# A change to a kernel

A Trainium2 kernel in Tile. Each change is traced through the code before it is run; then its result is given, and at the end why.

## The inputs

From the reference program:

~~~python
D_MODEL = 1024
BATCH = 1
SEQ = 256
DEPTH = 1
D_RNN = 1024
RNN_BLOCKS = 16
RNN_BW = D_RNN // RNN_BLOCKS
CONV_W = 4
LRU_C = 8.0
N_HEADS = 16
N_KV = 4
HEAD_DIM = 64
GROUP = N_HEADS // N_KV
WINDOW = 128
BLOCK_Q = 128
Q_DIM = N_HEADS * HEAD_DIM
KV_DIM = N_KV * HEAD_DIM
N_EXPERTS = 32
TOP_K = 4
D_FF = 1024
SWIGLU_LIMIT = 7.0
SWIGLU_ALPHA = 1.702
MOE_BLOCK = 128
EPS = 1e-6
SPLITS = (D_RNN, D_RNN, Q_DIM, KV_DIM, KV_DIM, D_MODEL, D_MODEL)
D_IN = sum(SPLITS)
kernel_name = "hybrid_rglru_swa_sink_moe_block"
_drawn_inputs = setup_inputs
def setup_inputs(seed: int = 0) -> dict:
    key = jax.random.key(seed)
    ks = jax.random.split(key, 24)
    f32 = jnp.float32
    L = DEPTH
    def nrm(k, shape, scale):
        return jax.random.normal(k, shape, f32) * scale
    def gain(k, shape):
        return 1.0 + 0.05 * jax.random.normal(k, shape, f32)
    u = jax.random.uniform(ks[12], (L, D_RNN), f32, 0.9, 0.999)
    sig = u ** (1.0 / LRU_C)
    rg_lambda = jnp.log(sig) - jnp.log1p(-sig)
    return {
        "x": nrm(ks[0], (BATCH, SEQ, D_MODEL), 1.0),
        "c": nrm(ks[1], (BATCH, D_MODEL), 1.0),
        "w_ada": nrm(ks[2], (L, D_MODEL, 6 * D_MODEL), 0.5 * D_MODEL ** -0.5),
        "b_ada": nrm(ks[3], (L, 6 * D_MODEL), 0.02),
        "norm_pre_mix": gain(ks[4], (L, D_MODEL)),
        "norm_post_mix": gain(ks[5], (L, D_MODEL)),
        "norm_pre_ffn": gain(ks[6], (L, D_MODEL)),
        "norm_post_ffn": gain(ks[7], (L, D_MODEL)),
        "w_in": nrm(ks[8], (L, D_MODEL, D_IN), D_MODEL ** -0.5),
        "b_in": nrm(ks[9], (L, D_IN), 0.02),
        "conv_w": nrm(ks[10], (L, CONV_W, D_RNN), CONV_W ** -0.5),
        "conv_b": nrm(ks[11], (L, D_RNN), 0.02),
        "rg_w_a": nrm(ks[13], (L, RNN_BLOCKS, RNN_BW, RNN_BW), RNN_BW ** -0.5),
        "rg_b_a": nrm(ks[14], (L, D_RNN), 0.02),
        "rg_w_x": nrm(ks[15], (L, RNN_BLOCKS, RNN_BW, RNN_BW), RNN_BW ** -0.5),
        "rg_b_x": nrm(ks[16], (L, D_RNN), 0.02),
        "rg_lambda": rg_lambda,
        "attn_sinks": nrm(ks[17], (L, N_HEADS), 0.5),
        "w_o_rnn": nrm(ks[18], (L, D_RNN, D_MODEL), D_RNN ** -0.5),
        "w_o_attn": nrm(ks[19], (L, Q_DIM, D_MODEL), Q_DIM ** -0.5),
        "w_out": nrm(ks[20], (L, D_MODEL, D_MODEL), D_MODEL ** -0.5),
        "router_w": nrm(ks[21], (L, D_MODEL, N_EXPERTS), D_MODEL ** -0.5),
        "router_b": nrm(ks[22], (L, N_EXPERTS), 0.01),
        "moe_w1": nrm(jax.random.fold_in(ks[23], 0), (L, N_EXPERTS, D_MODEL, 2 * D_FF), D_MODEL ** -0.5),
        "moe_b1": nrm(jax.random.fold_in(ks[23], 1), (L, N_EXPERTS, 2 * D_FF), 0.02),
        "moe_w2": nrm(jax.random.fold_in(ks[23], 2), (L, N_EXPERTS, D_FF, D_MODEL), D_FF ** -0.5),
        "moe_b2": nrm(jax.random.fold_in(ks[23], 3), (L, N_EXPERTS, D_MODEL), 0.02),
    }
def setup_inputs(seed=0):
    import zlib
    import numpy as np
    out = dict(_drawn_inputs(seed))
    spreads = {}
    factors = {'norm_post_ffn': 4.123,
     'rg_b_a': 8.0,
     'rg_b_x': 8.0,
     'attn_sinks': 4.331,
     'router_b': 3.359,
     'moe_b1': 8.0,
     'moe_b2': 8.0}
    for name, (base, spread) in spreads.items():
        noise = np.random.default_rng([zlib.crc32(name.encode()), seed]).standard_normal(out[name].shape)
        drawn = base * np.exp(spread * noise) if base else spread * noise
        out[name] = __import__('jax').numpy.asarray(drawn.astype(out[name].dtype))
    for name, factor in factors.items():
        out[name] = (out[name] * factor).astype(out[name].dtype)
    return out
~~~

## The kernel

This version passes the check below. Parts that the changes do not touch are left out, as marked.

~~~python
import math
from contextlib import ExitStack
import concourse.bass as bass
import concourse.tile as tile
from concourse import mybir
from concourse._compat import with_exitstack
F32 = mybir.dt.float32
F32R = mybir.dt.float32r
I32 = mybir.dt.int32
AF = mybir.ActivationFunctionType
OP = mybir.AluOpType
AX = mybir.AxisListType
ENG = mybir.EngineType
P = 128
D = 1024
S = 256
KC = D // P
# ... lines 18 to 31 stand in the diff
BIG = 3.0e38
VEC = {}
_o = 0
for _n, _w in (("b_ada", 48), ("n_pre_mix", 8), ("n_post_mix", 8), ("n_pre_ffn", 8), ("n_post_ffn", 8),
               ("b_xr", 8), ("b_gr", 8), ("b_q", 8), ("b_k", 2), ("b_ga_r", 8), ("b_ga_a", 8),
               ("cw0", 8), ("cw1", 8), ("cw2", 8), ("cw3", 8), ("cb", 8), ("rba", 8), ("rbx", 8), ("lam", 8)):
    VEC[_n] = (_o, _w)
    _o += _w
NVEC = _o
ROWS = {"v": (0, 256), "sink": (256, 16), "rb": (272, 32)}
NROW = 304
@with_exitstack
def tile_hybrid_block(ctx: ExitStack, tc: tile.TileContext, x_in, c, vecs, rows, w_ada, w_g1, w_qk, w_v, w_gate,
                      w_bd, w_or, w_oa, w_o, w_router, w1, b1, w2, b2, out):
    nc = tc.nc
    consts = ctx.enter_context(tc.tile_pool(name="consts", bufs=1))
    big = ctx.enter_context(tc.tile_pool(name="big", bufs=1))
    ring = ctx.enter_context(tc.tile_pool(name="ring", bufs=RING))
    sm = ctx.enter_context(tc.tile_pool(name="sm", bufs=2))
    psum = ctx.enter_context(tc.tile_pool(name="psum", bufs=1, space=bass.MemoryType.PSUM))
    before_experts = ExitStack()
    tmp = before_experts.enter_context(tc.tile_pool(name="tmp", bufs=5))
    ctx.enter_context(tc.manual_schedule())
    def wtile(src, shape, queue=nc.sync):
        t = ring.tile([P] + list(shape), F32, name="w", tag="w")
        queue.dma_start(out=t, in_=src)
        return t
    def rtile(shape, name):
        return ring.tile([P] + list(shape), F32, name=name, tag="w")
    def t2(shape=(512,), parts=P, name="t2"):
        return tmp.tile([parts] + list(shape), F32, name=name, tag="t2")
    def bank(tag, shape=(512,), parts=P):
        return psum.tile([parts] + list(shape), F32, name="bank_" + tag, tag=tag, bufs={"p": 3, "a": 5}[tag])
    x = big.tile([P, 2, D], F32, name="x", tag="x")
    cs = rtile((2, D), "cs")
    cb, sc_ = cs[:, 0], cs[:, 1]
    nc.sync.dma_start(out=cb, in_=bass.AP(tensor=c.tensor, offset=c.offset, ap=[[0, P], [1, D]]))
    for t in range(2):
        nc.sync.dma_start(out=x[:, t], in_=x_in[:, t])
    wada = [ring.tile([P, 2, D], F32, name="w", tag="w")]
    for n in range(2):
        nc.sync.dma_start(out=wada[0][:, n], in_=w_ada[0, :, n])
    vec = tmp.tile([P, NVEC], F32, name="vec", bufs=1)
    nc.scalar.dma_start(out=vec, in_=vecs)
    def v(name, j=None):
        o, w = VEC[name]
        return vec[:, o:o + w] if j is None else vec[:, o + j:o + j + 1]
    small = consts.tile([P, 8], F32, name="small")
# ... lines 80 to 83 left out
    b = bank("p")
    for _ in range(WARM):
        nc.tensor.matmul(b, zero[:, :P], zero, start=True, stop=True)
    diff = t2((P,), name="diff")
    nc.gpsimd.iota(diff, pattern=[[1, P]], base=0, channel_multiplier=-1, allow_small_or_imprecise_dtypes=True)
    ident = consts.tile([P, P], F32, name="ident")
    nc.vector.tensor_scalar(ident, diff, 0.0, None, op0=OP.is_equal)
    iota = consts.tile([P, S], F32, name="iota")
    nc.gpsimd.iota(iota, pattern=[[1, S]], base=0, channel_multiplier=0, allow_small_or_imprecise_dtypes=True)
    nd = t2((P + S,), name="nd")
    nd0, nd1 = nd[:, :P], nd[:, P:]
    nc.gpsimd.iota(nd0, pattern=[[1, P]], base=0, channel_multiplier=-1, allow_small_or_imprecise_dtypes=True)
    nc.gpsimd.affine_select(out=nd0, in_=nd0, pattern=[[-1, P]], compare_op=OP.is_ge, fill=NEG, base=0,
                            channel_multiplier=1)
    nc.gpsimd.iota(nd1, pattern=[[1, S]], base=-P, channel_multiplier=-1, allow_small_or_imprecise_dtypes=True)
    nc.gpsimd.affine_select(out=nd1, in_=nd1, pattern=[[-1, S]], compare_op=OP.is_ge, fill=NEG, base=P,
                            channel_multiplier=1)
    nc.gpsimd.affine_select(out=nd1, in_=nd1, pattern=[[1, S]], compare_op=OP.is_ge, fill=NEG, base=-1,
                            channel_multiplier=-1)
# ... lines 103 to 109 left out
    nc.vector.scalar_tensor_tensor(junk[:, 1], x[:, 1], 1.0, x[:, 1], op0=OP.mult, op1=OP.mult,
                                   accum_out=ssq[:, 1:2])
    def ada_dot(wt, n, j):
        nc.vector.scalar_tensor_tensor(wt[:, n], wt[:, n], 1.0, sc_, op0=OP.mult, op1=OP.mult,
                                       accum_out=ada[:, j:j + 1])
    rt = sm.tile([P, 2], F32, name="rs")
    nc.scalar.activation(rt, ssq, AF.Sqrt, bias=eps, scale=1.0 / D)
# ... lines 117 to 133 left out
    o_, _ = VEC["b_ada"]
# ... lines 135 to 139 left out
    def split(w, pool=True, mid=lambda: None):
        hi, lo = [ring.tile([P, 2 * D], F32R, name=n_, tag="w") for n_ in ("hi", "lo")]
# ... lines 142 to 177 left out
    for k in range(KC):
# ... lines 179 to 184 left out
        wt = rtile((2048,), "w")
# ... lines 186 to 194 left out
        if k < PLAIN:
            for f in range(16):
                nc.tensor.matmul(g1(f), wt[:, f * P:(f + 1) * P], hT[k], start=k == 0 and f % 2 == 0, stop=False,
                                 skip_group_check=True)
# ... lines 199 to 214 left out
    def mm_pair(w, z, mid, late=False):
        b = bank("p", (2, S))
        turns = [(n, i, k) for n in range(2) for i in range(3) for k in range(KC)]
        if late:
            turns.sort(key=lambda t: t[2])
        for j, (n, i, k) in enumerate(turns):
# ... lines 221 to 223 left out
            nc.tensor.matmul(b[:, n], w[n][m][:, k * P:(k + 1) * P], z[l][:, k],
                             start=k == 0 and i == 0 and (n == 0 or not late), stop=k == KC - 1 and i == 2,
                             skip_group_check=True)
# ... lines 227 to 245 left out
    def ev_gate(i, b):
        if i % 4 == 0:
            mgate[i // 4] = big.tile([P, KC, S], F32, name="mgate", tag="A" if i >= 4 else "sgr")
        for n in range(2):
            f = 2 * (i % 4) + n
            nc.scalar.activation(mgate[i // 4][:, f], b[:, n], AF.Tanh, scale=0.5,
                                 bias=v("b_ga_r" if i >= 4 else "b_ga_a", f))
# ... lines 253 to 274 left out
    def rnn_mm(u):
        xc = xcs[u]
        ba, bx = bank("a", (2, S)), bank("a", (2, S))
        for n in range(2):
            f = 2 * u + n
            for i, b in enumerate((ba, bx)):
                for h in range(2):
                    hs = slice(h * 64, (h + 1) * 64)
                    nc.tensor.matmul(b[hs, n], wbd[hs, i, f], xc[hs, n], start=True, stop=True)
        return ba, bx
    def rnn_gates(u, bb):
        _, r_, i_, a_ = unit(u)
# ... lines 287 to 299 left out
        nc.scalar.activation(z, z, AF.Sigmoid, scale=2.0 * math.sqrt(2.0 / math.pi))
# ... lines 301 to 334 left out
    def att_mm(pr, st):
        blk, gs = STEPS[st]
        n = P * (blk + 1)
        bb = [bank("a", (len(gs), n)) for _ in range(2)]
        for i, g in enumerate(gs):
            for half in range(2):
                hs = slice(half * 64, (half + 1) * 64)
# ... lines 342 to 368 left out
    def att_exp(pr, half):
        if half == 0:
            nc.scalar.activation(ess[pr], ess[pr], AF.Exp)
        for blk, gs in STEPS:
            t = att_tile(pr, half, blk, gs[0])
            for i, g in enumerate(gs):
                h = half * 4 + g
                nc.scalar.activation(t[:, i], t[:, i], AF.Exp, bias=nms[pr][:, blk, h:h + 1],
                                     accum_out=dens[pr][:, blk, h:h + 1])
# ... lines 378 to 399 left out
    def att_apply(pr, blk):
        o = bank("a", (4, P))
        for kb in range(blk + 1):
            for half in range(2):
                kv = pr * 2 + half
                nc.tensor.matmul(o[half * 64:(half + 1) * 64], vv[:, kb, kv * 64:(kv + 1) * 64], pTs[kb, half],
                                 start=kb == 0, stop=kb == blk)
        if not ya:
            ya.append(big.tile([P, KC, S], F32R, name="ya", tag="q"))
            ya.append(ring.tile([P, KC, S], F32R, name="ya", tag="w"))
        hi, lo = [t[:, pr * 4:pr * 4 + 4, blk * P:(blk + 1) * P] for t in ya]
        nc.scalar.activation(hi, o, AF.Copy)
        nc.vector.tensor_tensor(lo, o, hi, op=OP.subtract)
# ... lines 413 to 415 left out
    order = [(E // 2 + i) % E for i in range(E)]
    w_in_, whl, w1_first = {}, {}, []
    rest = [*range(8, 12), *range(16, 20), *range(12, 16), *range(20, 24)]
# ... lines 419 to 476 left out
    def merge_a(i, b):
        c_ = slice(2 * i, 2 * i + 2)
        nc.vector.scalar_tensor_tensor(mg[:, c_], mgate[0][:, c_], 1.0, b, op0=OP.add, op1=OP.mult)
    def merge_r(i, b):
        if not mgp:
            mgp.extend(big.tile([P, KC, S], F32R, name="mgp", tag=tag) for tag in ("sgr", "gr"))
        c_ = slice(2 * i, 2 * i + 2)
        t = t2((2, S))
        nc.vector.scalar_tensor_tensor(t, mgate[1][:, c_], 1.0, b, op0=OP.add, op1=OP.mult)
        nc.vector.tensor_tensor(mg[:, c_], mg[:, c_], t, op=OP.add)
        nc.scalar.activation(mgp[0][:, c_], mg[:, c_], AF.Copy)
        nc.vector.tensor_tensor(mgp[1][:, c_], mg[:, c_], mgp[0][:, c_], op=OP.subtract)
# ... lines 489 to 491 left out
    for i in range(22):
        if i == 14:
            mg = big.tile([P, KC, S], F32, name="mg", tag="h")
        mid, after = PLAN.get(i, ("", ""))
        step(i, evac[i], lambda: run(mid))
        if i == 0:
            for f in range(8):
                b_ = g1b[4 + f // 2][:, (f % 2) * S:(f % 2 + 1) * S]
                nc.vector.tensor_scalar(gr[:, f], b_, v("b_gr", f), None, op0=OP.add)
        run(after)
    nc.vector.tensor_tensor(ada[:, 16:48], ada[:, 16:48], vec[:, o_ + 16:o_ + 48], op=OP.add)
    gm, a2, gf, sh2 = ada[:, 16:24], ada[:, 32:40], ada[:, 40:48], ada[:, 24:32]
    nc.vector.tensor_tensor(gm, gm, v("n_post_mix"), op=OP.mult)
    nc.vector.scalar_tensor_tensor(a2, a2, 1.0, v("n_pre_ffn"), op0=OP.add, op1=OP.mult)
    nc.vector.tensor_tensor(gf, gf, v("n_post_ffn"), op=OP.mult)
    def spread(dst, col):
        for i in range(2):
            b = bank("p")
            for n in range(4):
                k = 4 * i + n
                nc.tensor.transpose(b[:, n * P:(n + 1) * P], col[:, k:k + 1].to_broadcast([P, P]), ident)
            nc.scalar.activation(dst(i), b, AF.Copy)
    rws = big.tile([P, 2, D], F32, name="rws", tag="h")
    b2s = [big.tile([E, 512], F32, name="b2s", tag=tag) for tag in ("k", "v")]
    for i in range(2):
        nc.scalar.dma_start(out=b2s[i], in_=b2[:, i * 512:(i + 1) * 512])
    b1t, b1r = [t2() for _ in range(2)], consts.tile([P, 2, 512], F32R, name="b1r")
    for h in range(2):
        for i in range(2):
            nc.scalar.dma_start(out=b1t[h][64 * i:64 * i + 64], in_=b1[64 * h:64 * h + 64])
    sel = consts.tile([P, 64], F32R, name="sel")
    nc.vector.tensor_tensor(sel, ident[:, 0:64], ident[:, 64:128], op=OP.add)
    sel2 = consts.tile([64, E], F32R, name="sel2")
    nc.vector.tensor_tensor(sel2, ident[:64, 0:E], ident[:64, E:2 * E], op=OP.add)
    slot = consts.tile([P, 2], F32, name="slot")
    nc.gpsimd.iota(slot[:, 0:1], pattern=[[0, 1]], base=0, channel_multiplier=1, allow_small_or_imprecise_dtypes=True)
    nc.vector.tensor_scalar(slot[:, 1:2], slot[:, 0:1], float(CAP), -float(CAP), op0=OP.is_ge, op1=OP.mult)
    nc.vector.tensor_tensor(slot[:, 0:1], slot[:, 0:1], slot[:, 1:2], op=OP.add)
    for h in range(2):
        nc.scalar.activation(b1r[:, h], b1t[h], AF.Copy)
        nc.vector.tensor_tensor(b1r[64:, h], b1t[h][64:], b1r[64:, h], op=OP.subtract)
    counts_ = t2((2, P), name="before")
    before, ones = counts_[:, 0], counts_[:, 1]
    nc.gpsimd.iota(before, pattern=[[1, P]], base=0, channel_multiplier=-1, allow_small_or_imprecise_dtypes=True)
    nc.vector.tensor_scalar(before, before, 0.0, None, op0=OP.is_gt)
    nc.vector.memset(ones, 1.0)
    ht = rtile((2, D), "ht")
    h2T = big.tile([P, 2, KC, P], F32, name="h2T", tag="A")
    lg = consts.tile([P, 2, E + 4], F32, name="lg")
    nc.gpsimd.memset(lg[:, :, E:], -BIG)
    top = consts.tile([P, 2, 8], F32, name="top")
    mk = consts.tile([P, 2, E + 4], F32, name="mk")
    gate = consts.tile([P, 2, E], F32, name="gate")
    gslot = consts.tile([P, 4], F32, name="gslot")
# ... lines 546 to 552 stand in the diff
    def w_out(t, ks):
        for h in range(2):
            for k in ks:
                w = whl[22 + k // 2][k % 2]
                mm3(mixb[t, h], [m_[:, k, t * P:(t + 1) * P] for m_ in mgp], [w_[:, halves(h)] for w_ in w], k == 0,
                    k == KC - 1)
    def square(src, t, i):
        j = t2()
        nc.scalar.activation(j, src, AF.Square, accum_out=sums[:, t, i:i + 1])
    def first_half(t, i, e=EPS):
        part = sm.tile([P, 1], F32, name="part")
        nc.vector.tensor_scalar(part, sums[:, t, i:i + 1], 1.0 / D, e, op0=OP.mult, op1=OP.add)
        return part
    def rstd2(t, i, part=None):
        part = first_half(t, i) if part is None else part
        r = sm.tile([P, 1], F32, name="rs2")
        nc.scalar.activation(r, sums[:, t, i + 1:i + 2], AF.Sqrt, bias=part, scale=1.0 / D)
        nc.vector.reciprocal(r, r)
        return r
    def residual(t, mid=lambda: None):
        m = [t2() for _ in range(2)]
        for h in range(2):
            square(mixb[t, h], t, h)
            nc.vector.tensor_tensor(m[h], mixb[t, h], rws[:, 0, halves(h)], op=OP.mult)
            if h == 0:
                part = first_half(t, 0, 4 * EPS)
        r = rstd2(t, 0, part)
        mid()
        for h in range(2):
            s = halves(h)
            nc.vector.scalar_tensor_tensor(x[:, t, s], m[h], r, x[:, t, s], op0=OP.mult, op1=OP.add)
            square(x[:, t, s], t, 2 + h)
        for h in range(2):
            s = halves(h)
# ... lines 587 to 590 left out
    def norm2(t, part, mid=lambda: None):
        mid()
        r = rstd2(t, 2, part)
        nc.vector.tensor_scalar(ht[:, t, halves(0)], ht[:, t, halves(0)], r, None, op0=OP.mult)
        nc.scalar.activation(ht[:, t, halves(1)], ht[:, t, halves(1)], AF.Copy, scale=r)
    def turn_h2(t):
        for h in range(2):
            b = bank("p", (4, P))
            for n in range(4):
                nc.tensor.transpose(b[:, n], ht[:, t, (4 * h + n) * P:(4 * h + n + 1) * P], ident)
            if h == 0:
                nc.vector.tensor_copy(h2T[:, t, 0:4], b)
            else:
                nc.scalar.activation(h2T[:, t, 4:8], b, AF.Copy)
    def shifts():
        b = bank("p", (E,))
        for k in range(KC):
            nc.tensor.matmul(b, sh2[:, k:k + 1].to_broadcast([P, P]), rw[:, k], start=k == 0, stop=k == KC - 1)
        nc.vector.tensor_tensor(row[:, 272:304], row[:, 272:304], b, op=OP.add)
    def logits(t):
        lb = bank("p", (E,))
# ... lines 612 to 614 left out
    def choose(t, lb):
        nc.vector.tensor_tensor(lg[:, t, :E], lb, row[:, 272:304], op=OP.add)
        nc.vector.max(out=top[:, t], in_=lg[:, t, :E])
        nc.vector.memset(top[:, t, 4:8], -BIG)
        nc.vector.match_replace(out=mk[:, t], in_to_replace=top[:, t], in_values=lg[:, t], imm_value=BIG)
        nc.vector.tensor_scalar(mask[:, t], mk[:, t, :E], 1.0e38, None, op0=OP.is_ge)
# ... lines 621 to 627 left out
    def weigh():
# ... lines 629 to 631 left out
        for t in range(2):
            nc.vector.scalar_tensor_tensor(gate[:, t], gate[:, t], 1.0, mask[:, t], op0=OP.mult, op1=OP.mult,
                                           accum_out=den_g[:, t:t + 1])
# ... lines 635 to 638 left out
    hts = []
    def split_tokens():
        hth = big.tile([P, 2, D], F32R, name="hth", tag="q")
        htl = ring.tile([P, 2, D], F32R, name="htl", tag="w")
        for t in range(2):
            nc.scalar.activation(hth[:, t], ht[:, t], AF.Copy)
            nc.gpsimd.tensor_tensor(htl[:, t], ht[:, t], hth[:, t], op=OP.subtract)
        hts.extend((hth, htl))
    def slots(b, t, out):
        nc.vector.tensor_tensor(out, iota[:, None, 0:CAP].to_broadcast([P, 4, CAP]),
                                pos[:, t, 4 * b:4 * b + 4, None].to_broadcast([P, 4, CAP]), op=OP.is_equal)
    def gather(b, i, ts=range(2), ps=None):
        if b not in xgs:
            pms = t3("pm", (2, 4, CAP), F32R)
            for t in range(2):
                slots(b, t, pms[:, t])
            xgs[b] = (big.tile([P, KC, 4, CAP], F32, name="xg", tag="A" if b % 2 else "gr"), pms)
        xg, pms = xgs[b]
        if ps is None:
            ps = bank("p", (2, 4 * CAP))
        for n in range(2):
            f = 2 * i + n
            parts = hts or [ht]
            for t in ts:
                for j, z in enumerate(parts):
                    nc.tensor.matmul(ps[:, n], z[:, t, f * P:(f + 1) * P], pms[:, t].rearrange("p a b -> p (a b)"),
                                     start=t == 0 and n == 0 if len(ts) == 1 else t == 0 and j == 0,
                                     stop=t == 1 and j == len(parts) - 1, skip_group_check=len(ts) == 1)
        if ts[-1] == 1:
            for n in range(2):
                f = 2 * i + n
                nc.scalar.activation(xg[:, f].rearrange("p e s -> p (e s)"), ps[:, n], AF.Identity, bias=sh2[:, f:f + 1])
        return ps
    for i in range(22, 26):
# ... lines 673 to 676 left out
        if i == 22:
            shifts()
            spread(lambda i: rws[:, 0, halves(i)], gm)
        if i == 23:
            spread(lambda i: rws[:, 1, halves(i)], a2)
            nc.scalar.activation(warm, eps, AF.Sqrt)
    def keep_warm(n):
        for _ in range(n):
            nc.tensor.matmul(warm_b, ident, rws[:, 0, halves(0)], start=True, stop=True)
    b0 = order[0] // 4
    pm0 = t2((2, 4, CAP))
    w_out(0, range(4, 8))
    part = residual(0)
    norm2(0, part)
    w_out(1, range(4, 8))
    part = residual(1, lambda: turn_h2(0))
    warm_b = bank("a")
    keep_warm(KW[0])
    lb = logits(0)
    keep_warm(KW[1])
    norm2(1, part, lambda: choose(0, lb))
    number(0)
    slots(b0, 0, pm0[:, 0])
    xgs[b0] = (None, pm0)
    turn_h2(1)
    keep_warm(KW[2])
    lb = logits(1)
    pss = [gather(b0, i, (0,), bank("a", (2, 4 * CAP))) for i in range(2)]
    choose(1, lb)
    number(1)
    pss += [gather(b0, i, (0,), bank("a", (2, 4 * CAP))) for i in range(2, 4)]
# ... lines 708 to 775 stand in the diff
    def turned(li):
        n = li.shape[-1] // P
        ps = bank("p", (n, P))
        for j in range(n):
            nc.tensor.transpose(ps[:, j], li[:, j * P:(j + 1) * P], ident)
# ... lines 781 to 834 stand in the diff
        for i, z in enumerate((pos, gate)):
            for t in range(2):
                z2 = t3("gl", (2, E))
                nc.vector.tensor_copy(z2, z[:, t, None, :].to_broadcast([P, 2, E]))
                nc.tensor.transpose(ps[:, i, t * P:(t + 1) * P], z2.rearrange("p a b -> p (a b)"), ident)
        gT = t3("pm", (S,))
        nc.vector.tensor_copy(gT[:E], ps[:E, 1])
        nc.scalar.activation(bt, ps, AF.Copy)
# ... lines 843 to 855 stand in the diff
    def bias2(gT):
        for t in range(2):
            for h in range(2):
# ... lines 859 to 870 stand in the diff
            if k < KC - len(spaces):
                ts.append(wtile(w1[e, k], (2 * D,)))
            else:
                t = big.tile([P, 2 * D], F32, name="w", tag=spaces[k - KC])
                nc.sync.dma_start(out=t, in_=w1[e, k])
                ts.append(t)
        return ts
    def w2_load(e):
        ts = [wtile(w2[e, k], (2, D)) for k in range(3 if e == order[-1] else 4)]
        if e == order[-1]:
            ts.append(rtile((2, D), "w"))
# ... lines 882 to 955 stand in the diff
        if n == E - 2:
            turn(act[e], aT_p)
        combine(G, ys, ts=(0,))
# ... lines 959 to 997 stand in the diff
    def combine_last(G, ys, stop):
        for i, t, h in ((0, 0, 0), (0, 0, 1), (0, 1, 0), (1, 0, 0), (1, 0, 1), (0, 1, 1), (1, 1, 0), (1, 1, 1)):
# ... lines 1000 to 1009 stand in the diff
    def out_gain(t, h):
        nc.vector.tensor_tensor(os[:, t, h], fb[t, h], gfr[:, h], op=OP.mult)
    def out_add(t, h, r, vector=True):
        o = os[:, t, h]
        if vector:
            nc.vector.scalar_tensor_tensor(o, o, r, x[:, t, halves(h)], op0=OP.mult, op1=OP.add)
        else:
            nc.scalar.activation(o, o, AF.Copy, scale=r)
            nc.gpsimd.tensor_tensor(o, o, x[:, t, halves(h)], op=OP.add)
        (nc.sync if vector else nc.scalar).dma_start(out=out[t * P:(t + 1) * P, halves(h)], in_=o)
    out_square(0, 0)
    out_gain(0, 1)
    out_square(0, 1)
    out_gain(0, 0)
    part = first_half(0, 0)
    out_square(1, 0)
    out_gain(1, 1)
    r0 = rstd2(0, 0, part)
    part = first_half(1, 0)
    out_square(1, 1)
    out_gain(1, 0)
    out_add(0, 0, r0)
    r1_ = rstd2(1, 0, part)
    out_add(0, 1, r0, False)
    out_add(1, 0, r1_)
    out_add(1, 1, r1_)
def kernel(**inputs):
# ... lines 1037 to 1048 left out
    cut = np.cumsum([0, D, D, D, 256, 256, D, D])
# ... lines 1050 to 1052 left out
    def pairs(w):
        n = w.shape[1] // 256
        return w.reshape(KC, P, n, 2, P).transpose(2, 1, 3, 0, 4)
    ada_order = [j for k in range(8) for j in (k, 8 + k)] + list(range(16, 48))
    w_ada = a["w_ada"].T.reshape(48, P, D)[ada_order].reshape(24, 2, P, D).transpose(0, 2, 1, 3)
    vecs = np.concatenate([cols(z) for z in (
        a["b_ada"], a["norm_pre_mix"], a["norm_post_mix"], a["norm_pre_ffn"], a["norm_post_ffn"],
        bi[0], bi[1], bi[2], bi[3], bi[5], bi[6], a["conv_w"][0], a["conv_w"][1], a["conv_w"][2], a["conv_w"][3],
        a["conv_b"], a["rg_b_a"], a["rg_b_x"], a["rg_lambda"])], axis=1)
    rows = np.concatenate([bi[4], a["attn_sinks"], a["router_b"]])[None]
    bd = np.stack([a[n].reshape(KC, 2, 64, 64).transpose(1, 2, 0, 3).reshape(P, KC, 64)
                   for n in ("rg_w_a", "rg_w_x")], axis=1).reshape(P, D)
    apart = lambda z: np.concatenate([z[..., 0::2], z[..., 1::2]], axis=-1)
    arrays = {
        "x": a["x"].reshape(2, P, D).transpose(1, 0, 2),
# ... lines 1068 to 1071 left out
        "w_g1": np.concatenate([wi[0], wi[1]], axis=1).reshape(KC, P, 2048),
        "w_qk": np.concatenate([pairs(wi[3]), pairs(wi[2])], axis=0),
        "w_v": wi[4].reshape(KC, P, S).transpose(1, 0, 2),
        "w_gate": np.concatenate([pairs(wi[6]), pairs(wi[5])], axis=0),
# ... lines 1076 to 1087 left out
    args = [nc.dram_tensor(k, z.shape, F32, kind="ExternalInput").ap() for k, z in arrays.items()]
    args.append(nc.dram_tensor("out_0_dram", (S, D), F32, kind="ExternalOutput").ap())
# ... lines 1090 to 1093 left out
~~~

## The check

Each version is built for the chip and then run in the instruction-level simulator with its race detector on. The run must end, and the outputs must be finite and agree with the reference within bounds. A version can fail by a data race, a semaphore race, a deadlock, NaN or inf, wrong values, a read of memory that it has not written, or a refusal by the build. The simulator fills memory that was never written with NaN and refuses most reads of bytes that still belong to an earlier tile. Tile gives a tile its slot at its first write; tiles of one tag take their slots in the order in which the code first writes them, while other ready work may be reordered; a deadlock over slots is found when the kernel is built.

## Change 1, to the kernel above

~~~diff
--- before.py
+++ after.py
@@ -18,14 +18,13 @@
 NH = 16
 E = 32
 CAP = 64
-ROUNDS = ((0, CAP), (64, 32), (96, 64), (160, 64), (224, 32))
+JOBS = 15
 EPS = 1e-6
 LIMIT = 7.0
 ALPHA = 1.702
 RING = 18
 WARM = 5
 KW = (2, 2, 1)
-AGAIN = 6
 NEG = -1.0e30
 PLAN = {0: ('', 'g0 s1'), 1: ('', 'h0 c1 s0 c0'), 2: ('A', 'g1 m1 A'), 3: ('R1 A M00 m0', 'h1 A R0 X00'), 4: ('d1 M01', 's3 X01'), 5: ('d0 M02', 'X02 E00 D0 A M10 A'), 6: ('', 'M11 N00 X10 M12'), 7: ('E01 s2 X11 N01', 'X12 T000 A'), 8: ('P00 T010', 'E10 c2 A T011'), 9: ('P01 m2', 'N10 c3 E11'), 10: ('', 'N11 D1 g3 q0 q1 S0 T100'), 11: ('P10 A T110', 'R2 T111 g2 m3'), 12: ('R3 P11', 'h2 A'), 13: ('S1', 'h3 d2 D2 d3 D3 A'), 14: ('', 'q2 S2 q3 y0 S3'), 15: ('A y2', ''), 16: ('y1', 'A'), 17: ('', 'A y3'), 19: ('', 'A A')}
 ISSUE = {-1: 'wwaww', 0: 'aw', 2: 'w', 5: 'a', 8: 'aw', 11: 'w', 14: 'aa', 19: 'aw', 21: 'w', 22: 'aw', 28: 'w', 29: 'w', 31: 'w', 33: 'a', 36: 'aa', 37: 'aw', 42: 'w', 43: 'wawwa', 49: 'w', 50: 'w', 52: 'awa', 54: 'w', 60: 'w', 64: 'e', 69: 'ww', 71: 'e', 72: 'e', 74: 'e', 76: 'eee'}
@@ -546,7 +545,6 @@
     mask = consts.tile([P, 2, E], F32, name="mask")
     pos = consts.tile([P, 2, E], F32, name="pos")
     sums = consts.tile([P, 2, 4], F32, name="sums")
-    cnt = consts.tile([1, E], I32, name="cnt")
     mixb = {(t, h): bank("a") for t in range(2) for h in range(2)}
     def halves(h):
         return slice(h * 512, (h + 1) * 512)
@@ -708,68 +706,66 @@
     slots(b0, 1, pm0[:, 1])
     xgs[b0] = (big.tile([P, KC, 4, CAP], F32, name="xg", tag="A" if b0 % 2 else "gr"), pm0)
     gather(b0, 0, (1,), pss[0])
-    nb = bank("p", (E,), 1)
+    nb = bank("p", (E,))
     for t in range(2):
-        nc.tensor.matmul(nb, ones[:, 0:1], mask[:, t], start=t == 0, stop=t == 1)
+        nc.tensor.matmul(nb, ones, mask[:, t], start=t == 0, stop=t == 1)
+    cnt = consts.tile([P, E], F32, name="cnt")
     nc.vector.tensor_copy(cnt, nb)
-    at_end = sorted(order[:AGAIN] + order[-2:])
-    assert at_end == list(range(at_end[0], at_end[0] + AGAIN + 2))
-    most = consts.tile([1, 1], I32, name="most")
-    nc.vector.tensor_reduce(most, cnt[:, at_end[0]:at_end[-1] + 1], axis=AX.X, op=OP.max)
+    jobs = consts.tile([P, 16], F32, name="jobs")
+    job_e, job_4e, job_s = [consts.tile([P, 16], F32, name=n_) for n_ in ("job_e", "job_4e", "job_s")]
+    job_i = consts.tile([1, 2, 16], I32, name="job_i")
+    def list_jobs():
+        v, n = t3("gl", (3, E)), 3 * E
+        flat = v.rearrange("p a b -> p (a b)")
+        rank = t3("ys", (n,))
+        nc.vector.tensor_scalar(rank, iota[:, :n], -1.0, float(n), op0=OP.mult, op1=OP.add)
+        for r in range(3):
+            nc.vector.tensor_scalar(v[:, r], cnt, float(CAP * (r + 1)), None, op0=OP.is_gt)
+        nc.vector.tensor_tensor(flat, flat, rank, op=OP.mult)
+        nc.vector.max(out=jobs[:, 0:8], in_=flat)
+        nc.vector.match_replace(out=rank, in_to_replace=jobs[:, 0:8], in_values=flat, imm_value=0.0)
+        nc.vector.max(out=jobs[:, 8:16], in_=rank)
+        nc.vector.tensor_scalar(job_e, jobs, -1.0, float(n), op0=OP.mult, op1=OP.add)
+        nc.vector.tensor_scalar(job_s, job_e, float(E), None, op0=OP.is_ge)
+        nc.vector.tensor_scalar(job_4e, job_e, float(2 * E), None, op0=OP.is_ge)
+        nc.vector.tensor_tensor(job_s, job_s, job_4e, op=OP.add)
+        nc.vector.scalar_tensor_tensor(job_e, job_s, -float(E), job_e, op0=OP.mult, op1=OP.add)
+        nc.vector.tensor_scalar(job_e, job_e, float(E - 1), None, op0=OP.min)
+        nc.vector.tensor_scalar(job_s, job_s, 1.0, float(CAP), op0=OP.add, op1=OP.mult)
+        nc.vector.tensor_scalar(job_4e, job_e, 4.0, None, op0=OP.mult)
+        nc.vector.tensor_copy(job_i[:, 0], jobs[0:1])
+        nc.vector.tensor_copy(job_i[:, 1], job_e[0:1])
     before_experts.close()
     tmp2 = ctx.enter_context(tc.tile_pool(name="tmp2", bufs=1))
     def t3(tag, shape=(512,), dtype=F32):
         return tmp2.tile([P] + list(shape), dtype, name=tag, tag=tag, bufs=1)
-    def shape(r):
-        s0, w = ROUNDS[r]
-        return s0, w, P // w, D // (P // w)
-    def gather1(e, r):
-        s0, w = ROUNDS[r]
-        pms = t3("gl", (2, w), F32R)
-        for t in range(2):
-            nc.vector.tensor_scalar(pms[:, t], iota[:, s0:s0 + w], pos[:, t, e:e + 1], None, op0=OP.is_equal)
-        ps = bank("p", (KC, w))
-        turns = [(f, t, z) for f in range(KC) for t in range(2) for z in hts]
-        for i, (f, t, z) in enumerate(turns):
-            nc.tensor.matmul(ps[:, f], z[:, t, f * P:(f + 1) * P], pms[:, t], start=i == 0, stop=i == len(turns) - 1,
-                             skip_group_check=True)
-        xg = t3("aT", (KC, w))
-        nc.vector.tensor_tensor(xg, ps, sh2[:, :, None].to_broadcast([P, KC, w]), op=OP.add)
-        return xg
     picks = {}
     def pick(e):
         picks[e] = tmp2.tile([P, 2, 2, CAP], F32R, name="pick", tag="pick", bufs=2)
         nc.gpsimd.tensor_copy(picks[e].rearrange("p a b s -> p (a b) s"),
                               sel[:, 4 * e % 64:4 * e % 64 + 4, None].to_broadcast([P, 4, CAP]))
-    def first(e, xk, w1t, ks=range(KC), bb=None, r=0):
-        _, w, q_, n_ = shape(r)
+    def first(xk, w1t, bias, ks=range(KC), bb=None):
         bb = bb or (bank("a"), bank("a"))
-        if r == 0 and e not in picks:
-            pick(e)
         for k in ks:
             if k == KC - 1:
                 for i, o in enumerate(bb):
-                    c0, rows_ = (4 * e + 2 * i) % 64, b1r[:, e // 16]
-                    if r == 0:
-                        nc.tensor.matmul(o, picks[e][:, i].rearrange("p a b -> p (a b)"), rows_, start=False, stop=False)
-                        continue
-                    for q in range(q_):
-                        nc.tensor.matmul(o[q * w:(q + 1) * w, :n_],
-                                         sel[:, c0 + q * n_ // 512:c0 + q * n_ // 512 + 1].bitcast(F32).to_broadcast([P, w]),
-                                         rows_[:, q * n_ % 512:q * n_ % 512 + n_].bitcast(F32), start=False, stop=False)
+                    hs = bias(i)
+                    for j, (m, z) in enumerate(hs):
+                        nc.tensor.matmul(o, m.rearrange("p a b -> p (a b)"), z, start=False, stop=False)
             for i, o in enumerate(bb):
-                for q in range(q_):
-                    c0 = i * D + q * n_
-                    nc.tensor.matmul(o[q * w:(q + 1) * w, :n_], xk(k), w1t[k][:, c0:c0 + n_], start=k == 0,
+                for q in range(2):
+                    c0 = i * D + q * 512
+                    nc.tensor.matmul(o[q * CAP:(q + 1) * CAP], xk(k), w1t[k][:, c0:c0 + 512], start=k == 0,
                                      stop=k == KC - 1)
         return bb
-    def swiglu(bb, r=0):
-        n_ = shape(r)[3]
-        g, l = [b[:, :n_] for b in bb]
-        gl, s, li = t3("gl", (n_,)), t3("ys", (n_,)), t3("aT" if r else "li", (n_,))
-        nc.vector.tensor_scalar(gl, g, LIMIT, None, op0=OP.min)
+    def bias1(e):
+        pick(e)
+        return lambda i: [(picks[e][:, i], b1r[:, e // 16])]
+    def swiglu(bb):
+        gl, s, li = t3("gl"), t3("ys"), t3("li")
+        nc.vector.tensor_scalar(gl, bb[0], LIMIT, None, op0=OP.min)
         nc.scalar.activation(s, gl, AF.Sigmoid, scale=ALPHA)
-        nc.vector.tensor_scalar(li, l, LIMIT, -LIMIT, op0=OP.min, op1=OP.max)
+        nc.vector.tensor_scalar(li, bb[1], LIMIT, -LIMIT, op0=OP.min, op1=OP.max)
         nc.vector.scalar_tensor_tensor(li, li, 1.0, gl, op0=OP.add, op1=OP.mult)
         nc.vector.tensor_tensor(li, li, s, op=OP.mult)
         return li
@@ -781,54 +777,28 @@
         return ps
     def turn(li, aT):
         nc.scalar.activation(aT, turned(li), AF.Copy)
-    def marks(e, r):
-        s0, w, q_, _ = shape(r)
-        pg = t3("gl", (2, q_, w))
-        for t in range(2):
-            nc.vector.tensor_scalar(pg[:, t], iota[:, None, s0:s0 + w].to_broadcast([P, q_, w]), pos[:, t, e:e + 1], None,
-                                    op0=OP.is_equal)
-        return pg
-    def spots(e, pg, i=1, G=None):
-        ps = bank("p", (S + 1,))
-        for t in range(2):
-            nc.tensor.transpose(ps[:, t * P:(t + 1) * P], pg[:, t].rearrange("p a b -> p (a b)"), ident)
-        for t in range(2):
-            nc.tensor.matmul(ps[:, S:], pg[:, t].rearrange("p a b -> p (a b)"), gate[:, t, e:e + 1], start=t == 0,
-                             stop=t == 1)
-        if G is None:
-            G = tmp2.tile([P, S], F32R, name="G", tag="G1", bufs=1)
-        g = gslot[:, i:i + 1]
-        nc.scalar.activation(G, ps[:, :S], AF.Copy)
-        nc.scalar.activation(g, ps[:, S:], AF.Copy)
-        return G, g
-    def second(aT, w2t, G, ks=range(KC), y=None, r=0, raw=False):
-        _, w, q_, n_ = shape(r)
+    def second(aT, w2t, ks=range(KC), y=None):
         y = y or bank("a")
-        j_ = n_ // P
         for k in ks:
-            lhs = aT[:, k % j_, k // j_ * w:(k // j_ + 1) * w]
-            for q in range(q_):
-                nc.tensor.matmul(y[q * w:(q + 1) * w, :n_], lhs, w2t[k // 2][:, k % 2, q * n_:(q + 1) * n_],
-                                 start=k == 0, stop=k == KC - 1)
-        return y if ks[-1] < KC - 1 or raw else second_out(y, G, r)
-    def second_out(y, G, r=0):
-        n_ = shape(r)[3]
-        hi, lo = [tmp2.tile([P, n_], F32R, name="ys", tag=tag, bufs=1) for tag in ("ys", "gl")]
-        nc.scalar.activation(hi, y[:, :n_], AF.Copy, scale=G[1])
-        nc.vector.scalar_tensor_tensor(lo, y[:, :n_], G[1], hi, op0=OP.mult, op1=OP.subtract)
+            for q in range(2):
+                nc.tensor.matmul(y[q * CAP:(q + 1) * CAP], aT[:, k % 4, k // 4 * CAP:(k // 4 + 1) * CAP],
+                                 w2t[k // 2][:, k % 2, q * 512:(q + 1) * 512], start=k == 0, stop=k == KC - 1)
+        return y
+    def gated(y, G):
+        hi, lo = [tmp2.tile([P, 512], F32R, name="ys", tag=tag, bufs=1) for tag in ("ys", "gl")]
+        nc.scalar.activation(hi, y, AF.Copy, scale=G[1])
+        nc.vector.scalar_tensor_tensor(lo, y, G[1], hi, op0=OP.mult, op1=OP.subtract)
         return hi, lo
-    def combine(G, ys, r=0, ts=range(2)):
-        _, w, q_, n_ = shape(r)
+    def combine(G, ys, ts=range(2)):
         for t in ts:
-            for q0 in range(0, q_, 2):
-                b = {q: bank("p", (n_,)) for q in (q0, q0 + 1)}
-                for i in (1, 0):
-                    for q in b:
-                        qs = slice(q * w, (q + 1) * w)
-                        nc.tensor.matmul(b[q], G[0][qs, t * P:(t + 1) * P], ys[i][qs], start=i == 1, stop=i == 0)
-                for q in b:
-                    d = ff[:, t, q * n_:(q + 1) * n_]
-                    nc.vector.tensor_tensor(d, d, b[q], op=OP.add)
+            b = [bank("p") for _ in range(2)]
+            for i in (1, 0):
+                for q in range(2):
+                    qs = slice(q * CAP, (q + 1) * CAP)
+                    nc.tensor.matmul(b[q], G[0][qs, t * P:(t + 1) * P], ys[i][qs], start=i == 1, stop=i == 0)
+            for q in range(2):
+                d = ff[:, t, halves(q)]
+                nc.vector.tensor_tensor(d, d, b[q], op=OP.add)
     bt = consts.tile([64, 2, S], F32R, name="bt")
     def rows_turned():
         ps = bank("p", (2, S), 64)
@@ -843,13 +813,16 @@
         nc.vector.tensor_tensor(bt[E:, 1], ps[E:, 1], bt[E:, 1], op=OP.subtract)
         nc.vector.tensor_scalar(bt[E:, 0], ps[E:, 0], 0.0, None, op0=OP.mult)
         return gT
-    def spots0(e, i=0, G=None):
+    def spots0(row_of, i=0, G=None, first_slot=None):
         ps = bank("p", (2, S))
-        nc.tensor.matmul(ps, sel2[:, e:e + 1].to_broadcast([64, P]), bt, start=True, stop=True)
+        nc.tensor.matmul(ps, row_of.to_broadcast([64, P]), bt, start=True, stop=True)
         if G is None:
             G = tmp2.tile([P, S], F32R, name="G", tag="G", bufs=1)
         g = gslot[:, i:i + 1]
-        nc.vector.tensor_scalar(G, ps[:, 0], slot[:, 0:1], None, op0=OP.is_equal)
+        if first_slot is None:
+            nc.vector.tensor_scalar(G, ps[:, 0], slot[:, 0:1], None, op0=OP.is_equal)
+        else:
+            nc.vector.tensor_scalar(G, ps[:, 0], first_slot, slot[:, 0:1], op0=OP.subtract, op1=OP.is_equal)
         nc.vector.scalar_tensor_tensor(t3("pg", (S,)), G, 1.0, ps[:, 1], op0=OP.mult, op1=OP.mult,
                                        accum_out=g)
         return G, g
@@ -859,12 +832,6 @@
                 b = bank("p")
                 nc.tensor.matmul(b, gT[:E, t * P:(t + 1) * P], b2s[h], start=True, stop=True)
                 nc.scalar.activation(ff[:, t, halves(h)], b, AF.Copy)
-    engines = [ENG.PE, ENG.Activation, ENG.DVE]
-    def more(n, r, body):
-        with tc.If(n > ROUNDS[r][0]):
-            body(r)
-            if r + 1 < len(ROUNDS):
-                more(n, r + 1, body)
     def w1_load(e, spaces=()):
         ts = w1_first if e == order[0] else []
         for k in range(len(ts), KC):
@@ -882,74 +849,51 @@
             for i in range(2):
                 nc.sync.dma_start(out=ts[3][:, i], in_=w2[e, 3, :, i])
         return ts
-    def first_more(e, r, w1t):
-        if r == 1 and not shared:
-            spare[:] = [bank("a"), bank("a")]
-        x1 = gather1(e, r)
-        first(e, lambda k: x1[:, k], w1t, bb=spare, r=r)
-        turn(swiglu(spare, r), held[e % 2, r])
-    def second_more(e, r, w2t):
-        G = spots(e, marks(e, r), 1)
-        combine(G, second(held[e % 2, r], w2t, G, y=shared[0] if shared else None, r=r), r)
-    held, act, num, w1ts, w2ts, spare, shared = {}, {}, {}, {}, {}, [], []
+    act, w1ts, w2ts = {}, {}, {}
     e = order[0]
     w1ts[e] = w1_load(e)
     bb = None
     xk = lambda e: lambda k: xgs[e // 4][0][:, k, e % 4]
     gather(b0, 1, (1,), pss[1])
-    bb = first(e, xk(e), w1ts[e], range(0, 2))
+    b1_ = bias1(e)
+    bb = first(xk(e), w1ts[e], b1_, range(0, 2))
     gather(b0, 2, (1,), pss[2])
-    bb = first(e, xk(e), w1ts[e], range(2, 4), bb)
+    bb = first(xk(e), w1ts[e], b1_, range(2, 4), bb)
     gather(b0, 3, (1,), pss[3])
-    bb = first(e, xk(e), w1ts[e], range(4, 8), bb)
+    bb = first(xk(e), w1ts[e], b1_, range(4, 8), bb)
     weigh()
     act[e] = swiglu(bb)
-    def note(e):
-        num[e] = nc.values_load(cnt[:, e:e + 1], engines=engines, min_val=0, max_val=S,
-                                skip_runtime_bounds_check_because="a count of the tokens")
     rest = lambda: None
     for n in range(1, E - 1):
         p_, e = order[n - 1], order[n]
         if n == 1:
             gT = rows_turned()
             split_tokens()
+            list_jobs()
         w1ts[e] = w1_load(e, ("sgr", "h", "A") if n == 1 else ())
+        b1_ = bias1(e)
+        bb = first(xk(e), w1ts[e], b1_, range(0, 1))
+        rest()
         if n == E - 2:
-            bb = first(e, xk(e), w1ts[e], range(0, 1))
-            rest()
-            bb = first(e, xk(e), w1ts[e], range(1, 4), bb)
+            bb = first(xk(e), w1ts[e], b1_, range(1, 4), bb)
             tail = rtile((2048,), "tail")
             gfr = tail[:, :D].rearrange("p (a b) -> p a b", a=2)
             spread(lambda i: gfr[:, i], gf)
             Gt = tmp2.tile([P, 2, S], F32R, name="G", tag="pm", bufs=1)
-            Gs = [spots0(f, 2 + i, Gt[:, i]) for i, f in enumerate(order[-2:])]
+            Gs = [spots0(sel2[:, f:f + 1], 2 + i, Gt[:, i]) for i, f in enumerate(order[-2:])]
             aT_p = tail[:, D:D + 512].rearrange("p (a b) -> p a b", a=4)
-            bb = first(e, xk(e), w1ts[e], range(4, 8), bb)
+            bb = first(xk(e), w1ts[e], b1_, range(4, 8), bb)
         else:
-            bb = first(e, xk(e), w1ts[e], range(0, 1))
-            rest()
-            bb = first(e, xk(e), w1ts[e], range(1, 8), bb)
-        if n >= AGAIN:
-            note(e)
-            more(num[e], 1, lambda r: first_more(e, r, w1ts[e]))
+            bb = first(xk(e), w1ts[e], b1_, range(1, 8), bb)
         w2ts[p_] = w2_load(p_)
         aT = t3("aT", (4, P))
         turn(act[p_], aT)
-        G = spots0(p_)
+        G = spots0(sel2[:, p_:p_ + 1])
         act[e] = swiglu(bb)
         if n == 1:
             ff = big.tile([P, 2, D], F32, name="ff", tag="h")
             bias2(gT)
-            halls = [big.tile([P, 4, P], F32, name="held", tag=tag) for tag in "kv"]
-            hall = big.tile([P, 4, 4, P], F32, name="held", tag="sgr")
-            halls += [hall[:, i] for i in range(4)]
-            for i in range(2):
-                held.update({(i, 2): halls[i], (i, 3): halls[2 + i], (i, 1): halls[4 + i][:, 0:2],
-                             (i, 4): halls[4 + i][:, 2:4]})
-        y = second(aT, w2ts[p_], G, raw=True)
-        if n > AGAIN:
-            more(num[p_], 1, lambda r: second_more(p_, r, w2ts[p_]))
-        ys = second_out(y, G)
+        ys = gated(second(aT, w2ts[p_]), G)
         if n < E - 4:
             for i in (0, 1) if n == 1 else (n % 4,):
                 gather(order[n - n % 4 + 4] // 4, i)
@@ -959,39 +903,71 @@
         rest = lambda G=G, ys=ys: combine(G, ys, ts=(1,))
     p_, e = order[-2:]
     w1ts[e], w2ts[p_], w2ts[e] = w1_load(e), w2_load(p_), w2_load(e)
-    bb = first(e, xk(e), w1ts[e], range(0, 1))
+    b1_ = bias1(e)
+    bb = first(xk(e), w1ts[e], b1_, range(0, 1))
     rest()
-    bb = first(e, xk(e), w1ts[e], range(1, 8), bb)
-    every = engines + [ENG.SP]
-    some = nc.values_load(most, engines=every, min_val=0, max_val=S,
-                          skip_runtime_bounds_check_because="a count of the tokens")
-    with tc.If(some > CAP):
-        spare[:] = [bank("a"), bank("a")]
-        shared.append(bank("a"))
-        note(e)
-        more(num[e], 1, lambda r: first_more(e, r, w1ts[e]))
-        more(num[p_], 1, lambda r: second_more(p_, r, w2ts[p_]))
-        more(num[e], 1, lambda r: second_more(e, r, w2ts[e]))
-        flat = w1ts[e]
-        wt = [w.rearrange("p (a b) -> p a b", a=2) for w in flat[:4]]
-        for f in order[:AGAIN]:
-            again = nc.values_load(cnt[:, f:f + 1], engines=every, min_val=0, max_val=S,
-                                   skip_runtime_bounds_check_because="a count of the tokens")
-            with tc.If(again > CAP):
-                for k in range(KC):
-                    nc.scalar.dma_start(out=flat[k], in_=w1[f, k])
-                first_more(f, 1, flat)
-                more(again, 2, lambda r: first_more(f, r, flat))
-                for k in range(4):
-                    nc.scalar.dma_start(out=wt[k], in_=w2[f, k])
-                second_more(f, 1, wt)
-                more(again, 2, lambda r: second_more(f, r, wt))
+    bb = first(xk(e), w1ts[e], b1_, range(1, 8), bb)
+    working = [ENG.PE, ENG.Activation, ENG.DVE, ENG.Pool]
+    job_b = [bank("a") for _ in range(3)]
+    job_w = [rtile((2 * D,), "w") for _ in range(KC)]
+    for_bias = consts.tile([P, 8], F32, name="for_bias")
+    nc.gpsimd.iota(for_bias, pattern=[[CAP, 2], [-1, 4]], base=0, channel_multiplier=1,
+                   allow_small_or_imprecise_dtypes=True)
+    high = consts.tile([P, 2], F32, name="high")
+    nc.gpsimd.iota(high[:, 0:1], pattern=[[0, 1]], base=0, channel_multiplier=1, allow_small_or_imprecise_dtypes=True)
+    nc.vector.tensor_scalar(high[:, 1:2], high[:, 0:1], float(CAP), -float(CAP), op0=OP.is_ge, op1=OP.mult)
+    nc.vector.tensor_scalar(for_bias, for_bias, high[:, 1:2], None, op0=OP.add)
+    nc.vector.tensor_scalar(high[:, 1:2], high[:, 0:1], float(E), -float(E), op0=OP.is_ge, op1=OP.mult)
+    nc.vector.tensor_tensor(high[:, 0:1], high[:, 0:1], high[:, 1:2], op=OP.add)
+    def job(j):
+        e = nc.values_load(job_i[:, 1, j:j + 1], engines=[ENG.Pool], min_val=0, max_val=E - 1,
+                           skip_runtime_bounds_check_because="limited to the last expert")
+        w1t, w2t = job_w, [t_.rearrange("p (a f) -> p a f", a=2) for t_ in job_w[:4]]
+        for k in range(KC):
+            nc.gpsimd.dma_start(out=w1t[k], in_=w1[bass.ds(e, 1), k].rearrange("o p f -> (o p) f"))
+        eq, at = t3("pg", (E,)), sm.tile([P, 2], F32, name="at")
+        nc.vector.tensor_scalar(eq, iota[:, :E], job_e[:, j:j + 1], None, op0=OP.is_equal)
+        for t in range(2):
+            nc.vector.scalar_tensor_tensor(t3("li", (E,)), eq, 1.0, pos[:, t], op0=OP.mult, op1=OP.mult,
+                                           accum_out=at[:, t:t + 1])
+        nc.vector.tensor_scalar(at, at, job_s[:, j:j + 1], None, op0=OP.subtract)
+        pms = t3("gl", (2, CAP), F32R)
+        for t in range(2):
+            nc.vector.tensor_scalar(pms[:, t], iota[:, :CAP], at[:, t:t + 1], None, op0=OP.is_equal)
+        ps = bank("p", (KC, CAP))
+        turns = [(f, t, z) for f in range(KC) for t in range(2) for z in hts]
+        for i, (f, t, z) in enumerate(turns):
+            nc.tensor.matmul(ps[:, f], z[:, t, f * P:(f + 1) * P], pms[:, t], start=i == 0, stop=i == len(turns) - 1,
+                             skip_group_check=True)
+        xg = t3("aT", (KC, CAP))
+        nc.vector.tensor_tensor(xg, ps, sh2[:, :, None].to_broadcast([P, KC, CAP]), op=OP.add)
+        row_of = sm.tile([64, 1], F32R, name="row_of")
+        nc.vector.tensor_scalar(row_of, high[:64, 0:1], job_e[:64, j:j + 1], None, op0=OP.is_equal)
+        picked = t3("gl", (8, CAP), F32R)
+        nc.vector.tensor_scalar(picked, for_bias[:, :, None].to_broadcast([P, 8, CAP]), job_4e[:, j:j + 1], None,
+                                op0=OP.is_equal)
+        bias = lambda i: [(picked[:, 4 * h + 2 * i:4 * h + 2 * i + 2], b1r[:, h]) for h in range(2)]
+        bb = first(lambda k: xg[:, k], w1t, bias, bb=job_b[:2])
+        for k in range(4):
+            nc.gpsimd.dma_start(out=w2t[k], in_=w2[bass.ds(e, 1), k].rearrange("o p a f -> (o p) a f"))
+        aT = t3("aT", (4, P))
+        turn(swiglu(bb), aT)
+        G = spots0(row_of, first_slot=job_s[:, j:j + 1])
+        combine(G, gated(second(aT, w2t, y=job_b[2]), G))
+    def left(j):
+        return nc.values_load(job_i[:, 0, j:j + 1], engines=working, min_val=0, max_val=3 * E,
+                              skip_runtime_bounds_check_because="the rank of a pair")
+    with tc.If(left(0) > 0):
+        job(0)
+        for j in range(1, JOBS):
+            with tc.If(left(j) > 0):
+                job(j)
     act[e] = swiglu(bb)
     nc.scalar.activation(warm, eps, AF.Sqrt)
-    y = second(aT_p, w2ts[p_], Gs[0], range(0, 2), bank("p"))
+    y = second(aT_p, w2ts[p_], range(0, 2), bank("p"))
     aT_e = t3("aT", (4, P))
     turn(act[e], aT_e)
-    y = second(aT_p, w2ts[p_], Gs[0], range(2, 4), y)
+    y = second(aT_p, w2ts[p_], range(2, 4), y)
     fb = {(t, h): bank("a") for t in range(2) for h in range(2)}
     for (t, h), b in fb.items():
         nc.tensor.matmul(b, ident, ff[:, t, halves(h)], start=True, stop=False, skip_group_check=True)
@@ -1000,10 +976,10 @@
             qs = slice(h * CAP, (h + 1) * CAP)
             nc.tensor.matmul(fb[t, h], G[0][qs, t * P:(t + 1) * P], ys[i][qs], start=False, stop=stop and i == 1,
                              skip_group_check=True)
-    ys = second(aT_p, w2ts[p_], Gs[0], range(4, 8), y)
-    y = second(aT_e, w2ts[e], Gs[1], range(0, 2), bank("p"))
+    ys = gated(second(aT_p, w2ts[p_], range(4, 8), y), Gs[0])
+    y = second(aT_e, w2ts[e], range(0, 2), bank("p"))
     combine_last(Gs[0], ys, False)
-    combine_last(Gs[1], second(aT_e, w2ts[e], Gs[1], range(2, 8), y), True)
+    combine_last(Gs[1], gated(second(aT_e, w2ts[e], range(2, 8), y), Gs[1]), True)
     os, junk = [rtile((2, 2, 512), n_) for n_ in ("os", "junk")]
     def out_square(t, h):
         nc.scalar.activation(junk[:, t, h], fb[t, h], AF.Square, accum_out=sums[:, t, h:h + 1])
~~~

### Trace

1. Hunks in order.
- Constants: `ROUNDS` and `AGAIN` go, `JOBS = 15` comes.
- The `[1, E]` I32 `cnt` goes.
- `nb` becomes `[P, E]`, `cnt` F32 `[P, E]`; `list_jobs` is new (tags gl, ys; `jobs`, `job_e`, `job_4e`, `job_s`, `job_i`); `gather1` goes; `first` takes a `bias` callback; `swiglu` is fixed at 512 on gl, ys, li.
- `marks` and `spots` go; `second`, `gated`, `combine` lose `r`.
- `spots0` takes `row_of`, `first_slot`.
- `more` goes.
- The expert loop loses `held` and its `If` blocks and calls `list_jobs` at n == 1.
- Tail: three "a" banks, eight new ring tiles `job_w`, `for_bias`, `high`, `job(j)` inside `tc.If`, GpSimd DMAs with `bass.ds(e, 1)`.
- The last `second` calls are wrapped in `gated`.

2. Counts. `matmul(nb, ones, mask[:, t])` with `ones` `[128,128]` puts the 32 counts on every partition, `start` on t == 0. `ones` lies in `tmp`, and the matmul is traced before `before_experts.close()`. `cnt` is written before `list_jobs` reads it.

3. `list_jobs` by numbers. n = 96, `rank[i] = 96 - i`, `v[r, e] = cnt > 64(r+1)`. Expert 5 with 140 tokens gives i = 5 and i = 37, values 91 and 59. For 59: `job_e` = 37, `job_s` = 1, then `job_e` = 5, `job_s` = 128, `job_4e` = 20. An empty job has value 0: index 96, `job_s` = 2, `job_e` = 32, cut to 31 by `OP.min`, and `left(j) > 0` skips it. Are 15 jobs enough? 256 × 4 = 1024 assignments; one job needs 65 tokens, two need 129, three need 193, so at least 64.33 tokens a job, and 1024 / 64.33 < 16. Fifteen covers it. Duplicate zeros in `match_replace` are replaced by zero, which changes nothing.

4. Tags around `list_jobs`. gl: the two `z2` tiles of `rows_turned` are released after their transposes, `v` follows. ys: `s` of the first `swiglu` has its last reader in that function. `t3` is defined before the call at n == 1. Neither chain loops back.

5. Static experts. The old r = 0 shape was w = 64, q_ = 2, n_ = 512; the new slices `o[q * CAP:(q + 1) * CAP]`, `c0 = i * D + q * 512` and `aT[:, k % 4, k // 4 * CAP:...]` equal it. The bias matmul at k = 7 has `start=False` onto bits set at k = 0 in all four quadrants, so it adds. `pick` has `bufs=2` and each tile is read in its own `first`.

6. Job bias. `for_bias[p, 4a+b] = 64a - b + (p mod 64)`; equality with 4e means p mod 64 = 4e + b - 64a. For e = 5: a = 0, rows 20 to 23; a = 1 gives negative rows, so zeros. For e = 31: a = 1, rows 60 to 63 against `b1r[:, 1]`. The slice `4h+2i : 4h+2i+2` matches `picks[e][:, i]`, rows 4e + 2i and 4e + 2i + 1. Both halves of 64 partitions are selected, as in `sel`.

7. Job slots. `at` is `pos[:, t, e] - job_s`, compared with 0..63. `high[:64, 0]` is p mod 32, so `row_of` equals `sel2[:, e]`. `G` is `pos - first_slot == slot`. The line that sets `pos` for unchosen tokens is left out. The gather `ps` is 8 × 64 = 512 fp32, one bank, `start` only at i == 0; each later f finds cleared bits on its own columns and overwrites. gl runs `pms`, `picked`, `gl`, `lo`; aT runs `xg`, `aT`; each predecessor's readers come earlier in the trace. li: `act[p_]` was read by `turn(act[e], aT_p)` at n == E - 2, so the slot is free.

8. Job DMAs. `w2t` are views of `job_w[:4]`, loaded after `first` reads them; Tile tracks that write-after-read on the tile. Source and destination are both F32, plain copies from GpSimd. Pool is in `working` and holds `e`. No GpSimd operand lies in PSUM. For a register offset on an SWDGE source the Trainium skill does not say.

9. PSUM tag "a", 5 slots. Across the `If`, `bb` holds 2 (read by `swiglu(bb)` after it) and `job_b` takes 3: 5 of 5. The old code had the same count with `spare` and `shared`, allocated inside the `If`. Afterwards `fb` needs 4: `bb` and `job_b` are released by then. Tag "p" has 3 slots and a job holds at most 2 at once in `combine`. Both fit.

10. Ring tag "w", 18 slots. Does `job_w` fit? Tiles alive when the `If` is entered:
- `htl`: a ring tile, read inside every job through `hts`: 1.
- `tail`: `aT_p` and `gfr` are read after the `If`: 1.
- `w2ts[p_]`: 4 tiles from `w2_load`, written before the `If`, read by `second(aT_p, ...)` after it.
- `w2ts[e]`: 3 + 1 = 4, the same pattern.
- `w1ts[e]`: 8, last read by `first(..., range(1, 8), bb)` before the `If`.
The sum is 18, which is the full ring of the passing code; that code reused these bytes under the old name, `flat = w1ts[e]`. Now the 8 `w1ts[e]` tiles have no reader after `first`, so they can be released before the block, leaving 10 held and 8 free. `job_w` needs 8: 18 of 18. `ht` is last read by `split_tokens` and by the gathers traced before it; `gather` uses `hts` afterwards. The lifetimes of ring tiles in left-out lines end before the experts as far as the old count of 18 implies. `os` and `junk` are written after the block, when `job_w` is released.

11. First write inside a branch. `job_w` and `job_b` are declared outside and first written in `job(0)`, under `tc.If(left(0) > 0)`. All later accesses, `job(1)` to `job(14)`, are nested in that same block, each rewriting all 8 tiles before reading; `job_b` matmuls begin with `start=k == 0`. Nothing reads them after the block, so a skipped branch leaves no unwritten read. The `If` is scheduled as a unit, and every `w1ts[e]` reader is traced before it, so the slot releases do not depend on work inside.

12. Tail additions. `for_bias` and `high` are written by GpSimd iota, then VectorE, before any job. `high[:, 0:1]` minus 32 is only right below partition 64, and only `[:64]` is read. `gslot[:, 0]` serves jobs; `Gs` use columns 2 and 3 and tag pm, untouched. Jobs add into `ff` before `matmul(b, ident, ff...)`. SBUF growth is under 1 KiB in `consts` and `sm`; `picked` is 2 KiB, the existing gl size; `cnt` stays 128 bytes a partition. The total cannot be formed from the printed lines. The removed `If` blocks take only Tile-made waits with them.

13. Weighing. Indices, accumulation flags and slot counts all close. The riskiest new access is the first write of `job_w` inside the branch with the ring at exactly 18 and "a" at exactly 5; it is closed by `first(xk(e), w1ts[e], b1_, range(1, 8), bb)` being the last reader of `w1ts[e]`. Remaining risks, none shown by a printed line: a slot deadlock at build, then a refusal over space or the dynamic DMA. The forecast is a pass.

Verdict before the run: it passes the check (chance of passing: 62 in 100).

### Result

The version passed the check. It also gave the right result on a Trainium2 chip.

## Why change 1 passed

A near version deadlocked:

~~~text
DeadlockException: Deadlock detected!
Tile bank_a_7170 (needed by I-7108, BassTileConditionalBlock from kernel.py::959) is waiting for a slot of tag 'a' of pool 'psum' (bufs=5); only 2 of that tag's slots are held (by bank_a_7042, bank_a_7043), but this control-flow block can't start until as many are free as its body uses.
If the tiles on a line above must be live at the same time, raise bufs= for their tag or give some of them another tag.
  line 1065, in kernel: with tile.TileContext(nc) as tc:
~~~

From that version to this one:

~~~diff
--- before.py
+++ after.py
@@ -19,5 +19,5 @@
 E = 32
 CAP = 64
-JOBS = 2
+JOBS = 15
 EPS = 1e-6
 LIMIT = 7.0
@@ -909,4 +909,5 @@
     bb = first(xk(e), w1ts[e], b1_, range(1, 8), bb)
     working = [ENG.PE, ENG.Activation, ENG.DVE, ENG.Pool]
+    job_b = [bank("a") for _ in range(3)]
     job_w = [rtile((2 * D,), "w") for _ in range(KC)]
     for_bias = consts.tile([P, 8], F32, name="for_bias")
@@ -947,5 +948,5 @@
                                 op0=OP.is_equal)
         bias = lambda i: [(picked[:, 4 * h + 2 * i:4 * h + 2 * i + 2], b1r[:, h]) for h in range(2)]
-        bb = first(lambda k: xg[:, k], w1t, bias)
+        bb = first(lambda k: xg[:, k], w1t, bias, bb=job_b[:2])
         for k in range(4):
             nc.gpsimd.dma_start(out=w2t[k], in_=w2[bass.ds(e, 1), k].rearrange("o p a f -> (o p) a f"))
@@ -953,13 +954,13 @@
         turn(swiglu(bb), aT)
         G = spots0(row_of, first_slot=job_s[:, j:j + 1])
-        combine(G, gated(second(aT, w2t), G))
-    def do_jobs(j):
-        left = nc.values_load(job_i[:, 0, j:j + 1], engines=working, min_val=0, max_val=3 * E,
+        combine(G, gated(second(aT, w2t, y=job_b[2]), G))
+    def left(j):
+        return nc.values_load(job_i[:, 0, j:j + 1], engines=working, min_val=0, max_val=3 * E,
                               skip_runtime_bounds_check_because="the rank of a pair")
-        with tc.If(left > 0):
-            job(j)
-            if j + 1 < JOBS:
-                do_jobs(j + 1)
-    do_jobs(0)
+    with tc.If(left(0) > 0):
+        job(0)
+        for j in range(1, JOBS):
+            with tc.If(left(j) > 0):
+                job(j)
     act[e] = swiglu(bb)
     nc.scalar.activation(warm, eps, AF.Sqrt)
~~~

The change could most easily have broken at PSUM tag "a", 5 slots by `bufs={"p": 3, "a": 5}`. The last expert's `bb` holds two of them across the `If`, since `act[e] = swiglu(bb)` reads it afterwards, so 3 are free. The deciding rule comes from the message, for a tag whose held tiles the body does not use, as here with `bb`: a control-flow block cannot start until as many slots are free as its body uses.

`job_b = [bank("a") for _ in range(3)]`, passed as `bb=job_b[:2]` and `y=job_b[2]`, makes all 15 jobs share three tiles: 2 + 3 = 5.

The near version called `first(lambda k: xg[:, k], w1t, bias)` and `second(aT, w2t)`, so `bb or (bank("a"), bank("a"))` and `y or bank("a")` made 3 new tiles per job. With `JOBS = 2` and the second job nested inside the first job's `If`, the outer body made 6. The message shows two slots held, by `bank_a_7042` and `bank_a_7043`, likely `bb`, and `bank_a_7170` waiting. It does not print how many the body was counted to use, only that 3 free were too few. No run is shown of the two versions in between: the shared banks with the old nesting, and fresh banks in the flat loop. The passing kernel had the same protection in `spare` and `shared`. This version also gave the right result on the chip.

The trace in hindsight. Step 9 decided it: 2 for `bb` plus 3 for `job_b` is 5 of 5. It never stated the block rule, and counted tag "p" only by tiles held at once. Step 10 recounts to 1 + 1 + 4 + 4 + 8 = 18, leaning partly on left-out lines. Step 4 is false in "the two `z2` tiles": the loops of `rows_turned` over `(pos, gate)` and `t` make four. Each is still released after its transpose, so its conclusion holds. Step 7 rested on the left-out `pos` line; steps 8 and 12 left the register-offset DMA and SBUF total open. The pass settles slots, space and the build of that DMA; whether any job ran for these inputs is not shown.

To carry over. When a change puts repeated work that allocates pool tiles inside a `tc.If`, count, for each tag with a slot held across the block by a tile that its body does not use, all slots held across it and the other tiles its body uses, nested blocks included, against `bufs`; here tiles made once and passed into each job kept the sum at 5 of 5. A tag with none held across the block is not bound by that sum: each job makes 7 tiles of tag "p" against 3 slots, and the version was built.
